# Folding the pooling group projection and its scale into the branch-A weight once per layer, with scratch buffers re-housed to make room

A Trainium2 kernel in raw Bass for eight cores, reviewed for correctness before it was run.

## The reference

~~~python
import jax, jax.numpy as jnp
from jax import lax
import numpy as np
D_MODEL = 1024
BATCH = 8
SEQ = 2048
DEPTH = 4
DEC_BATCH = 128
DEC_SEQ = 8
PAST_LEN = 16384
PAGE_SIZE = 128
POOL_WINDOWS = (2, 4, 8, 16)
N_POOL_GROUPS = len(POOL_WINDOWS)
POOL_GROUP_DIM = D_MODEL // 8
WIDTH_A = N_POOL_GROUPS * POOL_GROUP_DIM
POOL_BUF = max(POOL_WINDOWS) - 1
CHUNK = 128
N_SGU_HEADS = 8
SGU_HEAD_DIM = D_MODEL // N_SGU_HEADS
WIDTH_B = N_SGU_HEADS * SGU_HEAD_DIM
D_FF = 4 * D_MODEL
D_IN = WIDTH_A + 2 * WIDTH_B + 2 * D_MODEL
EPS = 1e-6
kernel_name = "pool_sgu_gated_hybrid_step"
def rmsnorm(x, g):
    xf = x.astype(jnp.float32)
    y = xf * lax.rsqrt(jnp.mean(xf * xf, axis=-1, keepdims=True) + EPS)
    return (y * g.astype(jnp.float32)).astype(x.dtype)
def layernorm(x, g, b):
    xf = x.astype(jnp.float32)
    mu = jnp.mean(xf, axis=-1, keepdims=True)
    xc = xf - mu
    y = xc * lax.rsqrt(jnp.mean(xc * xc, axis=-1, keepdims=True) + EPS)
    return (y * g.astype(jnp.float32) + b.astype(jnp.float32)).astype(x.dtype)
def pool_mixer(a, buf, start_pos, w_pg, pool_scale):
    bsz, t_len, _ = a.shape
    ext = jnp.concatenate([buf, a], axis=1)
    cs = jnp.cumsum(ext.astype(jnp.float32), axis=1)
    cs = jnp.pad(cs, ((0, 0), (1, 0), (0, 0)))
    pos = start_pos + jnp.arange(t_len)
    hi = cs[:, POOL_BUF + 1:POOL_BUF + 1 + t_len]
    means = []
    for g, w in enumerate(POOL_WINDOWS):
        sl = slice(g * POOL_GROUP_DIM, (g + 1) * POOL_GROUP_DIM)
        lo = cs[:, POOL_BUF + 1 - w:POOL_BUF + 1 - w + t_len, sl]
        cnt = jnp.minimum(w, pos + 1).astype(jnp.float32)[None, :, None]
        means.append((hi[..., sl] - lo) / cnt)
    d = (jnp.concatenate(means, axis=-1) - a.astype(jnp.float32)).astype(a.dtype)
    d = d.reshape(bsz, t_len, N_POOL_GROUPS, POOL_GROUP_DIM)
    y = jnp.einsum('btgc,gcd->btgd', d, w_pg).reshape(bsz, t_len, WIDTH_A) * pool_scale
    return y, ext[:, -POOL_BUF:]
def spatial_gating(u, v, w_s, b_s, ln_g, ln_b):
    bsz, t_len, _ = v.shape
    v = layernorm(v, ln_g, ln_b)
    n_chunks = -(-t_len // CHUNK)
    pad = n_chunks * CHUNK - t_len
    vp = jnp.pad(v, ((0, 0), (0, pad), (0, 0))).reshape(bsz, n_chunks, CHUNK, N_SGU_HEADS, SGU_HEAD_DIM)
    mask = jnp.tril(jnp.ones((CHUNK, CHUNK), dtype=bool))
    wm = jnp.where(mask[None], w_s, jnp.zeros((), w_s.dtype))
    s = jnp.einsum('hts,bnshd->bnthd', wm, vp) + b_s.T[None, None, :, :, None]
    s = s.reshape(bsz, n_chunks * CHUNK, WIDTH_B)[:, :t_len]
    return u * s, v
def layer(x, buf, start_pos, w_in, w_pg, pool_scale, w_s, b_s, ln_g, ln_b,
          w_ba, w_bb, w_out, w_up, w_down, g_pre_mix, g_post_mix, g_pre_ffn, g_post_ffn):
    h = rmsnorm(x, g_pre_mix)
    z = h @ w_in
    c0 = WIDTH_A
    c1 = c0 + WIDTH_B
    c2 = c1 + WIDTH_B
    c3 = c2 + D_MODEL
    a, u, v, ga, gb = z[..., :c0], z[..., c0:c1], z[..., c1:c2], z[..., c2:c3], z[..., c3:]
    ya, new_buf = pool_mixer(a, buf, start_pos, w_pg, pool_scale)
    yb, v_rows = spatial_gating(jax.nn.gelu(u), jax.nn.gelu(v), w_s, b_s, ln_g, ln_b)
    m = jax.nn.sigmoid(ga) * (ya @ w_ba) + jax.nn.sigmoid(gb) * (yb @ w_bb)
    x = x + rmsnorm(m @ w_out, g_post_mix)
    f = jnp.square(jax.nn.relu(rmsnorm(x, g_pre_ffn) @ w_up)) @ w_down
    x = x + rmsnorm(f, g_post_ffn)
    return x, new_buf, v_rows
def setup_inputs(seed: int = 0) -> dict:
    key = jax.random.key(seed)
    ks = jax.random.split(key, 24)
    f32 = jnp.float32
    def nrm(k, shape, scale):
        return jax.random.normal(k, shape, f32) * scale
    return {
        "x_prompt": nrm(ks[0], (BATCH, SEQ, D_MODEL), 1.0),
        "x_sample": nrm(ks[1], (DEC_BATCH, DEC_SEQ, D_MODEL), 1.0),
        "state_pool": nrm(ks[2], (DEPTH, DEC_BATCH, POOL_BUF, WIDTH_A), 1.0),
        "w_in": nrm(ks[3], (DEPTH, D_MODEL, D_IN), D_MODEL ** -0.5),
        "w_pool_grp": nrm(ks[4], (DEPTH, N_POOL_GROUPS, POOL_GROUP_DIM, POOL_GROUP_DIM), POOL_GROUP_DIM ** -0.5),
        "pool_scale": 1.0 + nrm(ks[5], (DEPTH, WIDTH_A), 0.1),
        "w_spatial": nrm(ks[6], (DEPTH, N_SGU_HEADS, CHUNK, CHUNK), 0.1),
        "b_spatial": 1.0 + nrm(ks[7], (DEPTH, N_SGU_HEADS, CHUNK), 0.1),
        "ln_v_g": 1.0 + nrm(ks[8], (DEPTH, WIDTH_B), 0.05),
        "ln_v_b": nrm(ks[9], (DEPTH, WIDTH_B), 0.02),
        "w_branch_a": nrm(ks[10], (DEPTH, WIDTH_A, D_MODEL), WIDTH_A ** -0.5),
        "w_branch_b": nrm(ks[11], (DEPTH, WIDTH_B, D_MODEL), WIDTH_B ** -0.5),
        "w_out": nrm(ks[12], (DEPTH, D_MODEL, D_MODEL), D_MODEL ** -0.5),
        "w_up": nrm(ks[13], (DEPTH, D_MODEL, D_FF), D_MODEL ** -0.5),
        "w_down": nrm(ks[14], (DEPTH, D_FF, D_MODEL), D_FF ** -0.5),
        "g_pre_mix": 1.0 + nrm(ks[15], (DEPTH, D_MODEL), 0.05),
        "g_post_mix": 1.0 + nrm(ks[16], (DEPTH, D_MODEL), 0.05),
        "g_pre_ffn": 1.0 + nrm(ks[17], (DEPTH, D_MODEL), 0.05),
        "g_post_ffn": 1.0 + nrm(ks[18], (DEPTH, D_MODEL), 0.05),
    }
def reference(x_prompt, x_sample, state_pool, w_in, w_pool_grp, pool_scale, w_spatial, b_spatial,
              ln_v_g, ln_v_b, w_branch_a, w_branch_b, w_out, w_up, w_down,
              g_pre_mix, g_post_mix, g_pre_ffn, g_post_ffn):
    xp = x_prompt
    xs = x_sample
    buf_p0 = jnp.zeros((xp.shape[0], POOL_BUF, WIDTH_A), xp.dtype)
    pool_p, pool_s, v_s = [], [], []
    for l in range(DEPTH):
        params = (w_in[l], w_pool_grp[l], pool_scale[l], w_spatial[l], b_spatial[l], ln_v_g[l], ln_v_b[l],
                  w_branch_a[l], w_branch_b[l], w_out[l], w_up[l], w_down[l],
                  g_pre_mix[l], g_post_mix[l], g_pre_ffn[l], g_post_ffn[l])
        xp, bp, _ = layer(xp, buf_p0, 0, *params)
        xs, bs, vs = layer(xs, state_pool[l], PAST_LEN, *params)
        pool_p.append(bp)
        pool_s.append(bs)
        v_s.append(vs)
    state_pool_prompt = jnp.stack(pool_p)
    state_pool_sample = jnp.stack(pool_s)
    state_v_sample = jnp.stack(v_s)
    return (xp, xs, state_pool_prompt, state_pool_sample, state_v_sample)
~~~

## The kernel before

This version passed the check below.

Parts that the change does not touch are left out, as marked.

~~~python
import numpy as np
from collections import deque
from contextlib import ExitStack
import concourse.bass as bass
import concourse.mybir as mybir
from concourse.bass_utils import run_bass_kernel_spmd
F32 = mybir.dt.float32
BF16 = mybir.dt.bfloat16
I32 = mybir.dt.int32
AF = mybir.ActivationFunctionType
ALU = mybir.AluOpType
D = 1024
DIN = 4608
DFF = 4096
DEPTH = 4
NCORES = 8
SEQ = 2048
EPS = 1e-6
TMAX = 768
NTOK = SEQ + 128
BLOCKS = [(0, 768, False), (768, 768, False), (1536, 512, True)]
C_A, C_U, C_V, C_GA, C_GB = 0, 512, 1536, 2560, 3584
NSLOT = 4
SLOT_ELEMS = 4096
ROT_BANKS = [0, 1, 2, 3, 4, 5]
AUX_BANKS = [6, 7]
NRING = 24
NX = 6
GRAN = 32
NSG = 5
SAME_ENGINE_SYNC = True
class Sched:
    def __init__(self, nc, es):
        self.nc = nc
        self.es = es
        self.eng = {"pe": nc.tensor, "act": nc.scalar, "dve": nc.vector, "pool": nc.gpsimd, "sp": nc.sync}
        self.sems = {}
        self.val = {}
        self.seen = {e: {} for e in self.eng}
        self.lw = {}
        self.rd = {}
        for e in ("pe", "act", "dve", "pool"):
            self.add_sem(e)
        self.ring = 0
# ... lines 45 to 48 left out
    def add_sem(self, key):
        name = "s_" + "_".join(str(k) for k in (key if isinstance(key, tuple) else (key,)))
        self.sems[key] = self.es.enter_context(self.nc.semaphore(name))
        self.val[key] = 0
    def op(self, eng, reads, writes, emit, semkey=None, inc=1, extra=()):
        e = self.eng[eng]
        own = semkey if semkey is not None else eng
# ... lines 56 to 96 left out
    def finish(self):
        e = self.eng["sp"]
        for i in range(NRING):
            key = ("d", i)
            if self.val[key] > 0:
                e.wait_ge(self.sems[key], self.val[key])
def build():
    nc = bass.Bass("TRN2", target_bir_lowering=False)
    def din(name, shape):
        return nc.dram_tensor(name, shape, F32, kind="ExternalInput").ap()
    def dout(name, shape):
        return nc.dram_tensor(name, shape, F32, kind="ExternalOutput").ap()
# ... lines 109 to 135 left out
    with es:
        S = Sched(nc, es)
        def sb(name, shape, dt):
            return es.enter_context(nc.sbuf_tensor(name, shape, dt))
        hT = sb("hT", [128, 8, NTOK], BF16)
        R = sb("R", [128, 32 * TMAX], BF16)
# ... lines 142 to 145 left out
        grow = [sb(f"grow{i}", [128, 1024], F32) for i in range(2)]
        wslot = [sb(f"wslot{i}", [128, SLOT_ELEMS], BF16) for i in range(NSLOT)]
        AW = 896
        LD = 16
        O_B0, O_B3, O_DT, O_AE = 0, 8 * TMAX, 16 * TMAX, 20 * TMAX
        B0 = R[:, O_B0:O_B0 + 8 * TMAX].rearrange("p (c t) -> p c t", c=8)
        B3 = R[:, O_B3:O_B3 + 8 * TMAX].rearrange("p (i f) -> p i f", f=1024)
        B1 = R[:, O_B3:O_B3 + 8 * TMAX].rearrange("p (c t) -> p c t", c=8)
        dT = R[:, O_DT:O_DT + 4 * TMAX].rearrange("p (g t) -> p g t", g=4)
        aext = R[:, O_AE:O_AE + 8 * AW].bitcast(F32).rearrange("p (g w) -> p g w", g=4)
        B2 = R[:, O_AE:O_AE + 8 * TMAX].rearrange("p (c t) -> p c t", c=8)
        fT = R[:, :].rearrange("p (c t) -> p c t", c=32)
        sgring = [sb(f"sg{i}", [128, 384], BF16) for i in range(NSG)]
        tmpA = [sb(f"tmpA{i}", [128, 400], F32) for i in range(2)]
        tmpB = [sb(f"tmpB{i}", [128, 400], F32) for i in range(2)]
        pcB = sb("pcB", [128, 48], F32)
        wpg = sb("wpg", [128, 4, 128], BF16)
        WmT = sb("WmT", [128, 8, 128], BF16)
        WsT = sb("WsT", [128, 8, 128], BF16)
        Cm = sb("Cm", [128, 8, 128], F32)
        Cs = sb("Cs", [128, 8, 128], F32)
        bb16 = sb("bb16", [128, 1024], BF16)
        ident = sb("ident", [128, 128], F32)
        ident16 = sb("ident16", [128, 128], BF16)
        trilT = sb("trilT", [128, 128], F32)
        bmask = sb("bmask", [128, 128], F32)
        rep16 = sb("rep16", [128, 128], BF16)
        invcnt = sb("invcnt", [128, 4, 15], F32)
        atail = sb("atail", [128, 4, 15], F32)
        t3 = sb("t3", [128, 16], F32)
        t3p = sb("t3p", [128, 16], F32)
        ssq = sb("ssq", [128, 8], F32)
        ssh = [sb(f"ssh{i}", [128, 8], F32) for i in range(2)]
# ... lines 179 to 188 left out
        ps = [es.enter_context(nc.psum_tensor(f"ps{i}", [128, 512], F32)) for i in range(8)]
# ... lines 190 to 194 left out
        def bank():
            return ROT_BANKS[nxt("rot", len(ROT_BANKS))]
        def aux():
            return AUX_BANKS[nxt("aux", len(AUX_BANKS))]
        def alt_eng():
            st["alt"] ^= 1
            return "act" if st["alt"] else "dve"
        def copy_op(eng, reads, writes, out, in_):
            if eng == "act":
                return S.op("act", reads, writes, lambda e: e.activation(out=out, in_=in_, func=AF.Copy))
            return S.op("dve", reads, writes, lambda e: e.tensor_copy(out=out, in_=in_))
        def span(lo, hi):
            return [("R", q) for q in range(lo // GRAN, (hi + GRAN - 1) // GRAN)]
        def chunk(base, c, t0, n):
            return span(base + c * TMAX + t0, base + c * TMAX + t0 + n)
        def chunks(base, cs, t0, n):
            return [k for c in cs for k in chunk(base, c, t0, n)]
        def b3row(i, f0=0, n=1024):
            return span(O_B3 + i * 1024 + f0, O_B3 + i * 1024 + f0 + n)
        def aek(g, lo, hi):
            return span(O_AE + 2 * (g * AW + lo), O_AE + 2 * (g * AW + hi))
        def hk(t0, n):
            return [("hT", t) for t in range(t0 // 128, (t0 + n) // 128)]
        xfree = deque(range(NX))
        def xslot():
            v = xfree.popleft()
            return v, xin[v], ("xin", v)
        def xdone(slot):
            xfree.append(slot[0])
        bgq = deque()
# ... lines 225 to 228 left out
        def tick(weight):
            pace["acc"] += pace["rate"] * weight
            while bgq and pace["acc"] >= 1.0:
                pace["acc"] -= 1.0
                for f in bgq.popleft():
                    f()
        def bg_step():
            for f in bgq.popleft():
                f()
        def drain_bg():
            while bgq:
                for f in bgq.popleft():
                    f()
        class Steps:
            def __init__(self):
                self.at = {}
            def add(self, step, f):
                self.at.setdefault(step, []).append(f)
            def flush(self):
                if self.at:
                    bgq.extend(self.at.get(q, []) for q in range(max(self.at) + 1))
        slab_list = deque()
        sfree = deque(range(NSLOT))
        sready = deque()
        def pump(limit=NSLOT, extra=()):
            while sfree and slab_list and limit > 0:
                limit -= 1
                src_ap, kc, ncols = slab_list.popleft()
                s = sfree.popleft()
                dst = wslot[s][:, 0:kc * ncols].rearrange("p (k n) -> p k n", k=kc)
                S.op("pool", [], [("wslot", s)], lambda e, dst=dst, src_ap=src_ap: e.dma_start(out=dst, in_=src_ap),
                     semkey=("w", s), inc=16, extra=extra)
                sready.append((s, dst))
        def take():
            return sready.popleft()
        def release(slab):
            sfree.append(slab[0])
            pump()
        def wview(w2d, c0, ncols):
            return w2d.rearrange("(k p) n -> p k n", p=128)[:, :, c0:c0 + ncols]
        def lngcol(l, c):
            return pcB[:, l * 8 + c: l * 8 + c + 1]
        def pscol(l, g):
            return pcB[:, 32 + l * 4 + g: 32 + l * 4 + g + 1]
        def x_src(tile):
            return xs if tile == 16 else xp[128 * tile:128 * (tile + 1), :]
        def x_dst(tile):
            return ys if tile == 16 else yp[128 * tile:128 * (tile + 1), :]
        def proj_group(kc, lhs_fn, rhs_fn, reads, N, b=None, start=True, stop=True):
            if b is None:
                b = bank()
            def emit(e):
                last = None
                for k in range(kc):
# ... lines 283 to 303 left out
        def sum_halves(n):
            S.op("dve", [("ssh", h, i) for h in range(2) for i in range(n)], [("ssq", i) for i in range(n)],
                 lambda e: e.tensor_tensor(out=ssq[:, 0:n], in0=ssh[0][:, 0:n], in1=ssh[1][:, 0:n], op=ALU.add))
        def square_acc(i, dst, dkey):
            q = nxt("sqj", 2)
            S.op("act", [("oT", i, 0), ("oT", i, 1)], [("sqj", q), dkey],
                 lambda e: e.activation(out=sqj[q][:, :], in_=oT[:, i, :], func=AF.Square, accum_out=dst))
        def newton(n, akeys, emit_a, dst, dkey):
            S.op("dve", akeys, ["nra"], emit_a)
            ai, ti, yi = (t[:, 0:n].bitcast(I32) for t in (nra, nrt, nry))
# ... lines 314 to 343 left out
        def make_h(i, norm, qh):
# ... lines 345 to 349 left out
            else:
                S.op("dve", okeys + [("grow", 1)], [("htok", qh)],
                     lambda e: e.tensor_tensor(out=htok[qh][:, :], in0=oT[:, i, :], in1=grow[1][:], op=ALU.mult))
        def trans_h(tile, qh, eng="act"):
            b = aux()
            pv = ps[b][:, :].bitcast(BF16).rearrange("p (c t) -> p c t", c=8)
            def emit(e):
                last = None
                for c in range(8):
# ... lines 359 to 371 left out
        def init_steps(tiles):
            P = Steps()
# ... lines 374 to 390 left out
        def boundary_steps(l, kind, tiles, more, pre):
            n = len(tiles)
            P = Steps()
# ... lines 394 to 421 left out
            elif more:
                e = p + 3 + 2 * (n - 1)
                P.add(e + 2, lambda: rsqrt(n, False))
                h_steps(P, e + 4, tiles, True, 2)
            P.flush()
        def prep_steps(l):
            sl = {}
            def ld_wsp():
# ... lines 430 to 432 left out
                S.dma([], [sl["bsb"][2]], sl["bsb"][1][:], b_sp[l:l + 1, :].broadcast_to([128, 1024]))
                sl["bb"] = xslot()
                S.dma([], [sl["bb"][2]], sl["bb"][1][:], ln_b[l:l + 1, :].broadcast_to([128, 1024]))
                sl["wpg"] = xslot()
                S.dma([], [sl["wpg"][2]], sl["wpg"][1][:, 0:512].rearrange("p (g d) -> p g d", g=4), w_pg[l].rearrange("g c d -> c g d"))
            def casts():
                S.op("dve", [sl["wpg"][2]], ["wpg"],
                     lambda e: e.tensor_copy(out=wpg[:].rearrange("p g d -> p (g d)"), in_=sl["wpg"][1][:, 0:512]))
                S.op("dve", [sl["bb"][2]], ["bb16"], lambda e: e.tensor_copy(out=bb16[:], in_=sl["bb"][1][:]))
                xdone(sl["wpg"])
                xdone(sl["bb"])
            def release_stage():
                xdone(sl["wsp"])
                xdone(sl["bsb"])
            def wm(h0):
                b = aux()
                def emit(e):
                    last = None
                    for hh in range(4):
                        last = e.transpose(out=ps[b][:, hh * 128:(hh + 1) * 128],
                                           in_=sl["wsp"][1][:, (h0 + hh) * 128:(h0 + hh + 1) * 128], identity=ident[:])
                    return last
                S.op("pe", [sl["wsp"][2], "ident"], [("ps", b)], emit)
                S.op("dve", [("ps", b), "trilT"], [("WmT", h0)],
                     lambda e: e.tensor_tensor(out=WmT[:, h0:h0 + 4, :], in0=ps[b][:, :].rearrange("p (a t) -> p a t", a=4),
                                               in1=trilT[:].unsqueeze(1).broadcast_to([128, 4, 128]), op=ALU.mult))
            def ws(h0):
                b = aux()
                def emit(e):
                    last = None
                    for hh in range(4):
                        last = e.matmul(ps[b][:, hh * 128:(hh + 1) * 128], lhsT=rep16[:, :],
                                        rhs=WmT[:, h0 + hh, 0:8].unsqueeze(1).broadcast_to([128, 16, 8]), start=True, stop=True)
                    return last
                S.op("pe", [("WmT", h0), "rep16"], [("ps", b)], emit)
                S.op("dve", [("ps", b), "bmask"], [("WsT", h0)],
                     lambda e: e.tensor_tensor(out=WsT[:, h0:h0 + 4, :], in0=ps[b][:, :].rearrange("p (a t) -> p a t", a=4),
                                               in1=bmask[:].unsqueeze(1).broadcast_to([128, 4, 128]), op=ALU.mult))
            def cc(h0, samp):
                b = aux()
                Wt, wkey = (WsT, "WsT") if samp else (WmT, "WmT")
                def emit(e):
                    last = None
                    for hh in range(4):
                        last = e.matmul(ps[b][:, hh * 128:(hh + 1) * 128], lhsT=bb16[:, (h0 + hh) * 128:(h0 + hh + 1) * 128],
                                        rhs=Wt[:, h0 + hh, :], start=True, stop=True)
                    return last
                S.op("pe", [(wkey, h0), "bb16"], [("ps", b)], emit)
                bsb = sl["bsb"][1][:].rearrange("p (h t) -> p h t", h=8)
                if not samp:
                    S.op("dve", [("ps", b), sl["bsb"][2]], [("Cm", h0)],
                         lambda e: e.tensor_tensor(out=Cm[:, h0:h0 + 4, :], in0=ps[b][:, :].rearrange("p (a t) -> p a t", a=4),
                                                   in1=bsb[:, h0:h0 + 4, :], op=ALU.add))
                else:
                    for hh in range(4):
                        S.op("dve", [("ps", b), sl["bsb"][2]], [("Cs", h0)],
                             lambda e, hh=hh: e.tensor_tensor(
                                 out=Cs[:, h0 + hh, :].rearrange("p (q r) -> p q r", r=8),
                                 in0=ps[b][:, hh * 128:(hh + 1) * 128].rearrange("p (q r) -> p q r", r=8),
                                 in1=bsb[:, h0 + hh, 0:8].unsqueeze(1).broadcast_to([128, 16, 8]), op=ALU.add))
            P = Steps()
            if l == 0:
                ld_wsp()
            else:
                P.add(0, ld_wsp)
            P.add(3 if l else 0, casts)
            P.add(4 if l else 1, lambda: wm(0))
            P.add(5 if l else 2, lambda: wm(4))
            P.add(7 if l else 4, lambda: ws(0))
            P.add(8 if l else 5, lambda: ws(4))
            P.add(9 if l else 6, lambda: cc(0, False))
            P.add(10 if l else 7, lambda: cc(4, False))
            P.add(11 if l else 8, lambda: cc(0, True))
            P.add(12 if l else 9, lambda: cc(4, True))
            P.add(12 if l else 9, release_stage)
            P.flush()
        blk_tiles = [list(range(0, 6)), list(range(6, 12)), list(range(12, 17))]
        stg_next = deque()
        def load_state(l):
            slot = xslot()
            view = slot[1][:, :].rearrange("p (a f) -> p a f", a=2)
            for hh in range(2):
                S.dma([], [slot[2]], view[0:120, hh, :], sp_in[l, hh * 120:(hh + 1) * 120, :])
            stg_next.append(slot)
        def mix_phase(l, bi, between=None):
            p0, npr, samp = BLOCKS[bi]
            T = npr + (128 if samp else 0)
            NT = T // 128
            subs = [(0, 384), (384, T - 384)]
            SBASE = LD + npr
            H = p0
            first = l == 0 and bi == 0
            W_A, W_V, W_U, W_GA, W_GB = 1.3, 0.15, 0.15, 0.7, 1.7
# ... lines 526 to 553 left out
            def samp_state():
                for hh in range(2):
                    b = aux()
                    def emit(e, b=b, hh=hh):
                        last = None
                        for g in range(4):
# ... lines 560 to 592 left out
            def a_outputs():
# ... lines 594 to 596 left out
                if samp:
                    b = aux()
                    def emit(e, b=b):
                        last = None
                        for g in range(4):
# ... lines 602 to 621 left out
            def pool_chain(g, seg, ta, tb, tk, t3x, t3k):
# ... lines 623 to 625 left out
                if kind == "p":
                    def E(off, length):
                        return aext[:, g, LD + c0 + off: LD + c0 + off + length]
                    def Tm(t, off, length):
                        return t[:, 15 + off: 15 + off + length]
                    outv = dT[:, g, c0:c0 + L]
                    keys_r = aek(g, c0 + LD - 15, LD + c0 + L)
                    keys_w = chunk(O_DT, g, c0, L)
                else:
                    def E(off, length):
                        return aext[:, g, SBASE:SBASE + 368].rearrange("p (q r) -> p q r", r=23)[
                            :, :, 15 + off:15 + off + length]
                    def Tm(t, off, length):
                        return t[:, 0:368].rearrange("p (q r) -> p q r", r=23)[:, :, 15 + off:15 + off + length]
                    outv = dT[:, g, npr:npr + 128].rearrange("p (q r) -> p q r", r=8)
                    keys_r = aek(g, SBASE, SBASE + 368)
                    keys_w = chunk(O_DT, g, npr, 128)
                lo = -14
                ops.append(lambda lo=lo: S.op("dve", keys_r, [tk[0]],
                           lambda e: e.tensor_tensor(out=Tm(ta, lo, L - lo), in0=E(lo, L - lo), in1=E(lo - 1, L - lo),
                                                     op=ALU.add)))
                cur, oth, ci = ta, tb, 0
                sh = 2
                while sh < w:
                    lo2 = lo + sh
                    ops.append(lambda cur=cur, oth=oth, ci=ci, lo2=lo2, sh=sh: S.op(
                        "dve", [tk[ci]], [tk[1 - ci]],
                        lambda e: e.tensor_tensor(out=Tm(oth, lo2, L - lo2), in0=Tm(cur, lo2, L - lo2),
                                                  in1=Tm(cur, lo2 - sh, L - lo2), op=ALU.add)))
                    lo = lo2
                    cur, oth = oth, cur
                    ci = 1 - ci
                    sh *= 2
                fix = (bi == 0 and kind == "p" and c0 == 0)
                if fix:
                    ops.append(lambda cur=cur, ci=ci: S.op(
                        "dve", [tk[ci], "invcnt"], [t3k],
                        lambda e: e.tensor_tensor(out=t3x[:, 0:15], in0=Tm(cur, 0, 15), in1=invcnt[:, g, :],
                                                  op=ALU.mult)))
                ops.append(lambda cur=cur, ci=ci: S.op(
                    "dve", [tk[ci]] + keys_r, keys_w,
                    lambda e: e.scalar_tensor_tensor(out=outv, in0=Tm(cur, 0, L), scalar=1.0 / w, in1=E(0, L),
                                                     op0=ALU.mult, op1=ALU.subtract)))
                if fix:
                    ops.append(lambda: S.op(
                        "dve", [t3k] + keys_r, keys_w,
                        lambda e: e.tensor_tensor(out=dT[:, g, 0:15], in0=t3x[:, 0:15], in1=E(0, 15),
                                                  op=ALU.subtract)))
                return ops
            def pooling(seg):
                out = []
                for (gA, gB) in ((3, 2), (1, 0)):
                    A = pool_chain(gA, seg, tmpA[0], tmpA[1], [("tmpA", 0), ("tmpA", 1)], t3, "t3")
                    Bc = pool_chain(gB, seg, tmpB[0], tmpB[1], [("tmpB", 0), ("tmpB", 1)], t3p, "t3p")
                    for i in range(max(len(A), len(Bc))):
                        if i < len(A):
                            out.append(A[i])
                        if i < len(Bc):
                            out.append(Bc[i])
                return out
            def u_group(slab, h, n, n0, N):
                sl, sv = slab
                hh = h % 4
                b = proj_group(8, lambda k: sv[:, k, hh * 128:(hh + 1) * 128], lambda k: hT[:, k, H + n0:H + n0 + N],
                               [("wslot", sl)] + hk(H + n0, N), N)
                S.op("act", [("ps", b)], chunk(O_B0, h, n0, N),
                     lambda e: e.activation(out=B0[:, h, n0:n0 + N], in_=ps[b][:, 0:N], func=AF.Gelu_apprx_tanh))
            def v_finish():
                for i in range(NT):
# ... lines 695 to 744 left out
            def pool_ops(k):
                for _ in range(k):
                    if pq:
                        pq.popleft()()
            for half in range(2):
                slab = take()
                for i in range(NT):
                    v_group(slab, half, i)
                    pool_ops(3 if samp else 2)
                    if half == 0 and i == 2:
                        a_outputs()
                    if first:
                        bg_step()
                    else:
                        tick(W_V)
                release(slab)
            pool_ops(len(pq))
            v_finish()
            def wpg_stage(n, n0, N):
                for g in (3, 2, 1, 0):
                    ck = chunk(O_DT, g, n0, N)
                    b = proj_group(1, lambda k: wpg[:, g, :], lambda k: dT[:, g, n0:n0 + N], ["wpg"] + ck, N)
                    S.op("act", [("ps", b), "pcB"], ck,
                         lambda e, b=b, g=g: e.activation(out=dT[:, g, n0:n0 + N], in_=ps[b][:, 0:N], func=AF.Copy,
                                                          scale=pscol(l, g)))
            if l == 0 and bi == 0:
                while not prep_done["v"]:
                    bg_step()
                set_pace(16 * W_U + 16 * W_GA + 15 * W_GB)
            def spatial(h, n, n0, N):
                tiles = list(range(n0 // 128, (n0 + N) // 128))
                b = bank()
                h4 = (h // 4) * 4
                def emit(e):
                    last = None
                    for ti, i in enumerate(tiles):
                        Wt = WsT if (samp and i == NT - 1) else WmT
                        last = e.matmul(ps[b][:, ti * 128:(ti + 1) * 128], lhsT=B3[:, i, h * 128:(h + 1) * 128],
                                        rhs=Wt[:, h, :], start=True, stop=True)
                    return last
                S.op("pe", [k for i in tiles for k in b3row(i, h * 128, 128)] + [("WmT", h4), ("WsT", h4)], [("ps", b)], emit)
                npt = len(tiles) - (1 if (samp and tiles[-1] == NT - 1) else 0)
                if npt > 0:
                    S.op("dve", [("ps", b), ("Cm", h4), "pcB"], [("ps", b)],
                         lambda e: e.scalar_tensor_tensor(
                             out=ps[b][:, 0:npt * 128].rearrange("p (a t) -> p a t", a=npt),
                             in0=ps[b][:, 0:npt * 128].rearrange("p (a t) -> p a t", a=npt),
                             scalar=lngcol(l, h), in1=Cm[:, h, :].unsqueeze(1).broadcast_to([128, npt, 128]),
                             op0=ALU.mult, op1=ALU.add))
                if npt < len(tiles):
                    S.op("dve", [("ps", b), ("Cs", h4), "pcB"], [("ps", b)],
                         lambda e: e.scalar_tensor_tensor(
                             out=ps[b][:, npt * 128:(npt + 1) * 128], in0=ps[b][:, npt * 128:(npt + 1) * 128],
                             scalar=lngcol(l, h), in1=Cs[:, h, :], op0=ALU.mult, op1=ALU.add))
                ck = chunk(O_B0, h, n0, N)
                S.op("dve", [("ps", b)] + ck, ck,
                     lambda e: e.tensor_tensor(out=B0[:, h, n0:n0 + N], in0=B0[:, h, n0:n0 + N],
                                               in1=ps[b][:, 0:N], op=ALU.mult))
            SLAG = 10
            for idx in range(16):
                h, n = idx // 2, idx % 2
                if idx % 8 == 0:
                    slab = take()
                u_group(slab, h, n, *subs[n])
                tick(W_U)
                if idx % 8 == 7:
                    release(slab)
                if samp and idx == SLAG - 1:
                    samp_v()
                if idx in (9, 12):
                    wpg_stage((idx - 9) // 3, *subs[(idx - 9) // 3])
                if idx >= SLAG:
                    spatial((idx - SLAG) // 2, (idx - SLAG) % 2, *subs[(idx - SLAG) % 2])
            jn = [(j, n) for j in range(8) for n in range(2)]
            sgq = {}
            gsl = {}
            def gate(idx, key):
                j, n = jn[idx]
                n0, N = subs[n]
                jj = j % 4
                if idx % 8 == 0:
                    gsl[key] = take()
                sl, sv = gsl[key]
                b = proj_group(8, lambda k: sv[:, k, jj * 128:(jj + 1) * 128], lambda k: hT[:, k, H + n0:H + n0 + N],
                               [("wslot", sl)] + hk(H + n0, N), N)
                q = nxt("sg", NSG)
                sgq[key, idx] = q
                S.op("act", [("ps", b)], [("sg", q)],
                     lambda e: e.activation(out=sgring[q][:, 0:N], in_=ps[b][:, 0:N], func=AF.Sigmoid))
                if idx % 8 == 7:
                    release(gsl[key])
            def branch_a(idx):
                j, n = jn[idx]
                n0, N = subs[n]
                if idx == 0:
                    gsl["ba"] = take()
                sl, sv = gsl["ba"]
                q = sgq["a", idx]
                b = proj_group(4, lambda k: sv[:, k, j * 128:(j + 1) * 128], lambda k: dT[:, k, n0:n0 + N],
                               [("wslot", sl)] + chunks(O_DT, range(4), n0, N), N)
                S.op("dve", [("ps", b), ("sg", q)], chunk(O_AE, j, n0, N),
                     lambda e: e.tensor_tensor(out=B2[:, j, n0:n0 + N], in0=ps[b][:, 0:N], in1=sgring[q][:, 0:N], op=ALU.mult))
                if idx == 15:
                    release(gsl["ba"])
            def branch_b(idx):
                j, n = jn[idx]
                n0, N = subs[n]
                jj = j % 4
                if idx % 8 == 0:
                    gsl["bb"] = take()
                sl, sv = gsl["bb"]
                q = sgq["b", idx]
                b = proj_group(8, lambda k: sv[:, k, jj * 128:(jj + 1) * 128], lambda k: B0[:, k, n0:n0 + N],
                               [("wslot", sl)] + chunks(O_B0, range(8), n0, N), N)
                S.op("dve", [("ps", b), ("sg", q)], [("ps", b)],
                     lambda e: e.tensor_tensor(out=ps[b][:, 0:N], in0=ps[b][:, 0:N], in1=sgring[q][:, 0:N], op=ALU.mult))
                ck = chunk(O_AE, j, n0, N)
                S.op("dve", [("ps", b)] + ck, ck,
                     lambda e: e.tensor_tensor(out=B2[:, j, n0:n0 + N], in0=B2[:, j, n0:n0 + N], in1=ps[b][:, 0:N], op=ALU.add))
                if idx % 8 == 7:
                    release(gsl["bb"])
            rows = None
            for idx in range(18):
                if idx < 16:
                    gate(idx, "a")
                if idx < SLAG:
                    q = 16 - SLAG + idx
                    spatial(q // 2, q % 2, *subs[q % 2])
                if idx >= 2:
                    branch_a(idx - 2)
                    tick(W_GA)
                if samp and idx == 2:
                    rows = samp_out()
            for idx in range(18):
                if idx < 16:
                    gate(idx, "b")
                if idx >= 2:
                    branch_b(idx - 2)
                    tick(W_GB)
                if samp and idx == 4:
                    samp_out2(rows)
            drain_bg()
# ... lines 887 to 896 left out
        def ffn_phase(l, bi):
            p0, npr, samp = BLOCKS[bi]
            T = npr + (128 if samp else 0)
            NT = T // 128
            subs = [(0, 384), (384, T - 384)]
            H = p0
# ... lines 903 to 955 left out
            for half in range(2):
                banks = [bank() for _ in range(NT)]
                for ks in range(4):
# ... lines 959 to 966 left out
                    for i in range(NT):
                        proj_group(8, lambda k: fT[:, ks * 8 + k, i * 128:(i + 1) * 128], lambda k: sv[:, k, :],
                                   [("wslot", sl)] + chunks(0, range(ks * 8, ks * 8 + 8), i * 128, 128), 512,
                                   b=banks[i], start=(ks == 0), stop=(ks == 3))
                        if half == 0 and ks < 3:
                            tick(1.35)
                        if ks == 3:
                            if final and half == 1:
                                evict_out(banks[i], i, half, lambda: finish_scale(i))
                                if i > 0:
                                    finish_tile(i - 1)
                            else:
                                evict_out(banks[i], i, half)
                    release(slab)
            if final:
                finish_tile(NT - 1)
        for l in range(DEPTH):
            w_in_l = w_in[l]
            for bi in range(3):
                for c0 in (C_A, C_V, C_V + 512, C_U, C_U + 512, C_GA):
                    slab_list.append((wview(w_in_l, c0, 512), 8, 512))
                slab_list.append((wview(w_ba[l], 0, 1024), 4, 1024))
                slab_list.append((wview(w_in_l, C_GA + 512, 512), 8, 512))
                for half in range(2):
                    slab_list.append((wview(w_in_l, C_GB + 512 * half, 512), 8, 512))
                    slab_list.append((wview(w_bb[l], 512 * half, 512), 8, 512))
                for half in range(2):
                    slab_list.append((wview(w_out[l], 512 * half, 512), 8, 512))
            for bi in range(3):
                for s8 in range(8):
                    slab_list.append((wview(w_up[l], 512 * s8, 512), 8, 512))
                for half in range(2):
                    for ks in range(4):
                        slab_list.append((wview(w_down[l, 1024 * ks:1024 * (ks + 1), :], 512 * half, 512), 8, 512))
        def first_x(i, after=()):
            S.dma(list(after), [("oT", i, 0), ("oT", i, 1)], oT[:, i, :], x_src(i))
        S.op("dve", [], ["nra"], lambda e: e.memset(nra[:, :], 1.0))
        S.op("act", ["nra"], ["nrt"], lambda e: e.activation(out=nrt[:, :], in_=nra[:, :], func=AF.Ln))
        first_x(0)
        gz, ez = xslot(), xslot()
# ... lines 1007 to 1009 left out
        S.op("dve", [], [ez[2]], lambda e: e.memset(ez[1][0:1, 0:128], 1.0))
        S.dma([], ["ident"], ident[:], c_ident)
        row_now[1] = (0, 0)
        for half in range(2):
            b = bank()
            S.op("pe", [gz[2], ez[2]], [("ps", b)],
                 lambda e: e.matmul(ps[b][:, 0:512], lhsT=ez[1][:, 0:128], rhs=gz[1][:, half * 512:(half + 1) * 512],
                                    start=True, stop=True))
# ... lines 1018 to 1059 left out
        S.op("dve", [rpk], ["rep16"], lambda e: e.tensor_copy(out=rep16[:], in_=rp[:, 0:128]))
        xdone(rp_slot)
        pst_slot = xslot()
        _, pst, pstk = pst_slot
        S.dma([], [pstk], pst[0:32, 0:128], ln_g.rearrange("l (c p) -> (l c) p", p=128))
        S.dma([], [pstk], pst[32:48, 0:128], pool_scale.rearrange("l (c p) -> (l c) p", p=128))
        prep_done = {"v": False}
        def pcb():
            b = aux()
            S.op("pe", [pstk, "ident"], [("ps", b)],
                 lambda e: e.transpose(out=ps[b][:, 0:48], in_=pst[0:48, 0:128], identity=ident[0:48, 0:48]))
            S.op("dve", [("ps", b)], ["pcB"], lambda e: e.tensor_copy(out=pcB[:], in_=ps[b][:, 0:48]))
            xdone(pst_slot)
        def mark():
            prep_done["v"] = True
        bgq.append([pcb])
        prep_steps(0)
        bgq.append([mark])
        init_steps(blk_tiles[1])
        init_steps(blk_tiles[2])
        for l in range(DEPTH):
            for bi in range(3):
                mix_phase(l, bi, second_part if l == 0 and bi == 0 else None)
                boundary_steps(l, 0, blk_tiles[bi], True, 2 if bi > 0 else 5)
            for bi in range(3):
                if bi == 0 and l + 1 < DEPTH:
                    prep_steps(l + 1)
                ffn_phase(l, bi)
                if l < DEPTH - 1 or bi < 2:
                    boundary_steps(l, 1, blk_tiles[bi], l < DEPTH - 1, 5)
        drain_bg()
        S.finish()
    return nc
_CONSTS = None
def _consts():
    global _CONSTS
    if _CONSTS is None:
# ... lines 1097 to 1107 left out
        _CONSTS = dict(c_ident=ident, c_tril=tril, c_bmask=bmask, c_rep=rep, c_invcnt=invcnt)
    return _CONSTS
_NC = None
def kernel(x_prompt, x_sample, state_pool, w_in, w_pool_grp, pool_scale, w_spatial, b_spatial,
# ... lines 1112 to 1115 left out
    if _NC is None:
        _NC = build()
# ... lines 1118 to 1141 left out
~~~

## The change

The pooling branch applies a 128×128 group matrix, a per-channel scale and then `w_branch_a`, all linear, so the change multiplies them once per layer into a bf16 weight `Wf` and applies `Wf` directly to `dT`. This removes `wpg_stage` from every block and loads the `w_ba` slab only in block 0 of each layer. To pay for the 8 KiB per partition of `Wf`, the pooling scratch moves into the tail of `R` and into the sigmoid ring, and the bf16 copy of `ln_b` moves into the unused half of the `wpg` staging slot. Slabs gain a key so that `w_ba` can be taken by name.

~~~diff
--- before.py
+++ after.py
@@ -26,9 +26,9 @@
 AUX_BANKS = [6, 7]
 NRING = 24
 NX = 6
 GRAN = 32
-NSG = 5
+NSG = 6
 SAME_ENGINE_SYNC = True
 class Sched:
     def __init__(self, nc, es):
         self.nc = nc
@@ -154,18 +154,20 @@
         dT = R[:, O_DT:O_DT + 4 * TMAX].rearrange("p (g t) -> p g t", g=4)
         aext = R[:, O_AE:O_AE + 8 * AW].bitcast(F32).rearrange("p (g w) -> p g w", g=4)
         B2 = R[:, O_AE:O_AE + 8 * TMAX].rearrange("p (c t) -> p c t", c=8)
         fT = R[:, :].rearrange("p (c t) -> p c t", c=32)
-        sgring = [sb(f"sg{i}", [128, 384], BF16) for i in range(NSG)]
-        tmpA = [sb(f"tmpA{i}", [128, 400], F32) for i in range(2)]
-        tmpB = [sb(f"tmpB{i}", [128, 400], F32) for i in range(2)]
+        sgt = sb("sgt", [128, NSG * 384], BF16)
+        sgring = [sgt[:, i * 384:(i + 1) * 384] for i in range(NSG)]
+        O_TA = O_AE + 8 * AW
+        tmpA = [R[:, O_TA + i * 800:O_TA + (i + 1) * 800].bitcast(F32) for i in range(2)]
+        tmpB = [sgt[:, i * 1152:i * 1152 + 800].bitcast(F32) for i in range(2)]
         pcB = sb("pcB", [128, 48], F32)
-        wpg = sb("wpg", [128, 4, 128], BF16)
+        wpgT = sb("wpgT", [128, 4, 128], BF16)
+        Wf = sb("Wf", [128, 4, 1024], BF16)
         WmT = sb("WmT", [128, 8, 128], BF16)
         WsT = sb("WsT", [128, 8, 128], BF16)
         Cm = sb("Cm", [128, 8, 128], F32)
         Cs = sb("Cs", [128, 8, 128], F32)
-        bb16 = sb("bb16", [128, 1024], BF16)
         ident = sb("ident", [128, 128], F32)
         ident16 = sb("ident16", [128, 128], BF16)
         trilT = sb("trilT", [128, 128], F32)
         bmask = sb("bmask", [128, 128], F32)
@@ -252,16 +254,19 @@
         sready = deque()
         def pump(limit=NSLOT, extra=()):
             while sfree and slab_list and limit > 0:
                 limit -= 1
-                src_ap, kc, ncols = slab_list.popleft()
+                src_ap, kc, ncols, key = slab_list.popleft()
                 s = sfree.popleft()
                 dst = wslot[s][:, 0:kc * ncols].rearrange("p (k n) -> p k n", k=kc)
                 S.op("pool", [], [("wslot", s)], lambda e, dst=dst, src_ap=src_ap: e.dma_start(out=dst, in_=src_ap),
                      semkey=("w", s), inc=16, extra=extra)
-                sready.append((s, dst))
-        def take():
-            return sready.popleft()
+                sready.append((s, dst, key))
+        def take(key=None):
+            q = next(q for q in range(len(sready)) if sready[q][2] == key)
+            s, dst, _ = sready[q]
+            del sready[q]
+            return s, dst
         def release(slab):
             sfree.append(slab[0])
             pump()
         def wview(w2d, c0, ncols):
@@ -435,16 +440,30 @@
                 S.dma([], [sl["bb"][2]], sl["bb"][1][:], ln_b[l:l + 1, :].broadcast_to([128, 1024]))
                 sl["wpg"] = xslot()
                 S.dma([], [sl["wpg"][2]], sl["wpg"][1][:, 0:512].rearrange("p (g d) -> p g d", g=4), w_pg[l].rearrange("g c d -> c g d"))
             def casts():
-                S.op("dve", [sl["wpg"][2]], ["wpg"],
-                     lambda e: e.tensor_copy(out=wpg[:].rearrange("p g d -> p (g d)"), in_=sl["wpg"][1][:, 0:512]))
-                S.op("dve", [sl["bb"][2]], ["bb16"], lambda e: e.tensor_copy(out=bb16[:], in_=sl["bb"][1][:]))
-                xdone(sl["wpg"])
+                sl["b16"] = sl["wpg"][1][:, 512:1024].bitcast(BF16)
+                S.op("dve", [sl["bb"][2]], ["bb16", sl["wpg"][2]],
+                     lambda e: e.tensor_copy(out=sl["b16"], in_=sl["bb"][1][:]))
                 xdone(sl["bb"])
+            def group_linear():
+                b = aux()
+                def emit(e):
+                    last = None
+                    for g in range(4):
+                        last = e.transpose(out=ps[b][:, g * 128:(g + 1) * 128], in_=sl["wpg"][1][:, g * 128:(g + 1) * 128],
+                                           identity=ident[:])
+                    return last
+                S.op("pe", [sl["wpg"][2], "ident"], [("ps", b)], emit)
+                for g in range(4):
+                    S.op("act", [("ps", b), "pcB"], [("wpgT", g)],
+                         lambda e, g=g: e.activation(out=wpgT[:, g, :], in_=ps[b][:, g * 128:(g + 1) * 128], func=AF.Copy,
+                                                     scale=pscol(l, g)))
             def release_stage():
                 xdone(sl["wsp"])
                 xdone(sl["bsb"])
+                xdone(sl["wpg"])
+                prep_done["v"] = True
             def wm(h0):
                 b = aux()
                 def emit(e):
                     last = None
@@ -473,12 +492,12 @@
                 Wt, wkey = (WsT, "WsT") if samp else (WmT, "WmT")
                 def emit(e):
                     last = None
                     for hh in range(4):
-                        last = e.matmul(ps[b][:, hh * 128:(hh + 1) * 128], lhsT=bb16[:, (h0 + hh) * 128:(h0 + hh + 1) * 128],
+                        last = e.matmul(ps[b][:, hh * 128:(hh + 1) * 128], lhsT=sl["b16"][:, (h0 + hh) * 128:(h0 + hh + 1) * 128],
                                         rhs=Wt[:, h0 + hh, :], start=True, stop=True)
                     return last
-                S.op("pe", [(wkey, h0), "bb16"], [("ps", b)], emit)
+                S.op("pe", [(wkey, h0), "bb16", sl["wpg"][2]], [("ps", b)], emit)
                 bsb = sl["bsb"][1][:].rearrange("p (h t) -> p h t", h=8)
                 if not samp:
                     S.op("dve", [("ps", b), sl["bsb"][2]], [("Cm", h0)],
                          lambda e: e.tensor_tensor(out=Cm[:, h0:h0 + 4, :], in0=ps[b][:, :].rearrange("p (a t) -> p a t", a=4),
@@ -494,18 +513,19 @@
             if l == 0:
                 ld_wsp()
             else:
                 P.add(0, ld_wsp)
-            P.add(3 if l else 0, casts)
-            P.add(4 if l else 1, lambda: wm(0))
-            P.add(5 if l else 2, lambda: wm(4))
-            P.add(7 if l else 4, lambda: ws(0))
-            P.add(8 if l else 5, lambda: ws(4))
-            P.add(9 if l else 6, lambda: cc(0, False))
-            P.add(10 if l else 7, lambda: cc(4, False))
-            P.add(11 if l else 8, lambda: cc(0, True))
-            P.add(12 if l else 9, lambda: cc(4, True))
-            P.add(12 if l else 9, release_stage)
+            P.add(6 if l else 0, casts)
+            P.add(7 if l else 1, lambda: wm(0))
+            P.add(8 if l else 2, lambda: wm(4))
+            P.add(10 if l else 4, lambda: ws(0))
+            P.add(11 if l else 5, lambda: ws(4))
+            P.add(12 if l else 6, lambda: cc(0, False))
+            P.add(13 if l else 7, lambda: cc(4, False))
+            P.add(14 if l else 8, lambda: cc(0, True))
+            P.add(15 if l else 9, lambda: cc(4, True))
+            P.add(15 if l else 9, release_stage)
+            P.add(12 if l else 9, group_linear)
             P.flush()
         blk_tiles = [list(range(0, 6)), list(range(6, 12)), list(range(12, 17))]
         stg_next = deque()
         def load_state(l):
@@ -640,17 +660,17 @@
                     outv = dT[:, g, npr:npr + 128].rearrange("p (q r) -> p q r", r=8)
                     keys_r = aek(g, SBASE, SBASE + 368)
                     keys_w = chunk(O_DT, g, npr, 128)
                 lo = -14
-                ops.append(lambda lo=lo: S.op("dve", keys_r, [tk[0]],
+                ops.append(lambda lo=lo: S.op("dve", keys_r, tk[0],
                            lambda e: e.tensor_tensor(out=Tm(ta, lo, L - lo), in0=E(lo, L - lo), in1=E(lo - 1, L - lo),
                                                      op=ALU.add)))
                 cur, oth, ci = ta, tb, 0
                 sh = 2
                 while sh < w:
                     lo2 = lo + sh
                     ops.append(lambda cur=cur, oth=oth, ci=ci, lo2=lo2, sh=sh: S.op(
-                        "dve", [tk[ci]], [tk[1 - ci]],
+                        "dve", tk[ci], tk[1 - ci],
                         lambda e: e.tensor_tensor(out=Tm(oth, lo2, L - lo2), in0=Tm(cur, lo2, L - lo2),
                                                   in1=Tm(cur, lo2 - sh, L - lo2), op=ALU.add)))
                     lo = lo2
                     cur, oth = oth, cur
@@ -658,13 +678,13 @@
                     sh *= 2
                 fix = (bi == 0 and kind == "p" and c0 == 0)
                 if fix:
                     ops.append(lambda cur=cur, ci=ci: S.op(
-                        "dve", [tk[ci], "invcnt"], [t3k],
+                        "dve", tk[ci] + ["invcnt"], [t3k],
                         lambda e: e.tensor_tensor(out=t3x[:, 0:15], in0=Tm(cur, 0, 15), in1=invcnt[:, g, :],
                                                   op=ALU.mult)))
                 ops.append(lambda cur=cur, ci=ci: S.op(
-                    "dve", [tk[ci]] + keys_r, keys_w,
+                    "dve", tk[ci] + keys_r, keys_w,
                     lambda e: e.scalar_tensor_tensor(out=outv, in0=Tm(cur, 0, L), scalar=1.0 / w, in1=E(0, L),
                                                      op0=ALU.mult, op1=ALU.subtract)))
                 if fix:
                     ops.append(lambda: S.op(
@@ -674,10 +694,10 @@
                 return ops
             def pooling(seg):
                 out = []
                 for (gA, gB) in ((3, 2), (1, 0)):
-                    A = pool_chain(gA, seg, tmpA[0], tmpA[1], [("tmpA", 0), ("tmpA", 1)], t3, "t3")
-                    Bc = pool_chain(gB, seg, tmpB[0], tmpB[1], [("tmpB", 0), ("tmpB", 1)], t3p, "t3p")
+                    A = pool_chain(gA, seg, tmpA[0], tmpA[1], [span(O_TA, O_TA + 800), span(O_TA + 800, O_TA + 1600)], t3, "t3")
+                    Bc = pool_chain(gB, seg, tmpB[0], tmpB[1], [[("sg", 0), ("sg", 1), ("sg", 2)], [("sg", 3), ("sg", 4), ("sg", 5)]], t3p, "t3p")
                     for i in range(max(len(A), len(Bc))):
                         if i < len(A):
                             out.append(A[i])
                         if i < len(Bc):
@@ -753,21 +773,15 @@
                     pool_ops(3 if samp else 2)
                     if half == 0 and i == 2:
                         a_outputs()
                     if first:
-                        bg_step()
+                        if not prep_done["v"]:
+                            bg_step()
                     else:
                         tick(W_V)
                 release(slab)
             pool_ops(len(pq))
             v_finish()
-            def wpg_stage(n, n0, N):
-                for g in (3, 2, 1, 0):
-                    ck = chunk(O_DT, g, n0, N)
-                    b = proj_group(1, lambda k: wpg[:, g, :], lambda k: dT[:, g, n0:n0 + N], ["wpg"] + ck, N)
-                    S.op("act", [("ps", b), "pcB"], ck,
-                         lambda e, b=b, g=g: e.activation(out=dT[:, g, n0:n0 + N], in_=ps[b][:, 0:N], func=AF.Copy,
-                                                          scale=pscol(l, g)))
             if l == 0 and bi == 0:
                 while not prep_done["v"]:
                     bg_step()
                 set_pace(16 * W_U + 16 * W_GA + 15 * W_GB)
@@ -800,8 +814,22 @@
                 S.op("dve", [("ps", b)] + ck, ck,
                      lambda e: e.tensor_tensor(out=B0[:, h, n0:n0 + N], in0=B0[:, h, n0:n0 + N],
                                                in1=ps[b][:, 0:N], op=ALU.mult))
             SLAG = 10
+            fold_slab = {}
+            def fold(q):
+                g, half = q // 2, q % 2
+                if q == 0:
+                    fold_slab["s"] = take("ba")
+                ks, kv = fold_slab["s"]
+                b = aux()
+                S.op("pe", [("wpgT", g), ("wslot", ks)], [("ps", b)],
+                     lambda e: e.matmul(ps[b][:, 0:512], lhsT=wpgT[:, g, :], rhs=kv[:, g, half * 512:(half + 1) * 512],
+                                        start=True, stop=True))
+                copy_op("act" if half else "dve", [("ps", b)], [("Wf", g, half)], Wf[:, g, half * 512:(half + 1) * 512],
+                        ps[b][:, 0:512])
+                if q == 7:
+                    release(fold_slab["s"])
             for idx in range(16):
                 h, n = idx // 2, idx % 2
                 if idx % 8 == 0:
                     slab = take()
@@ -810,10 +838,10 @@
                 if idx % 8 == 7:
                     release(slab)
                 if samp and idx == SLAG - 1:
                     samp_v()
-                if idx in (9, 12):
-                    wpg_stage((idx - 9) // 3, *subs[(idx - 9) // 3])
+                if bi == 0 and idx >= 10:
+                    fold(idx - 10)
                 if idx >= SLAG:
                     spatial((idx - SLAG) // 2, (idx - SLAG) % 2, *subs[(idx - SLAG) % 2])
             jn = [(j, n) for j in range(8) for n in range(2)]
             sgq = {}
@@ -835,18 +863,13 @@
                     release(gsl[key])
             def branch_a(idx):
                 j, n = jn[idx]
                 n0, N = subs[n]
-                if idx == 0:
-                    gsl["ba"] = take()
-                sl, sv = gsl["ba"]
                 q = sgq["a", idx]
-                b = proj_group(4, lambda k: sv[:, k, j * 128:(j + 1) * 128], lambda k: dT[:, k, n0:n0 + N],
-                               [("wslot", sl)] + chunks(O_DT, range(4), n0, N), N)
+                b = proj_group(4, lambda k: Wf[:, k, j * 128:(j + 1) * 128], lambda k: dT[:, k, n0:n0 + N],
+                               [("Wf", g, j // 4) for g in range(4)] + chunks(O_DT, range(4), n0, N), N)
                 S.op("dve", [("ps", b), ("sg", q)], chunk(O_AE, j, n0, N),
                      lambda e: e.tensor_tensor(out=B2[:, j, n0:n0 + N], in0=ps[b][:, 0:N], in1=sgring[q][:, 0:N], op=ALU.mult))
-                if idx == 15:
-                    release(gsl["ba"])
             def branch_b(idx):
                 j, n = jn[idx]
                 n0, N = subs[n]
                 jj = j % 4
@@ -866,8 +889,10 @@
             rows = None
             for idx in range(18):
                 if idx < 16:
                     gate(idx, "a")
+                if bi == 0 and idx < 2:
+                    fold(6 + idx)
                 if idx < SLAG:
                     q = 16 - SLAG + idx
                     spatial(q // 2, q % 2, *subs[q % 2])
                 if idx >= 2:
@@ -982,23 +1007,23 @@
                 finish_tile(NT - 1)
         for l in range(DEPTH):
             w_in_l = w_in[l]
             for bi in range(3):
-                for c0 in (C_A, C_V, C_V + 512, C_U, C_U + 512, C_GA):
-                    slab_list.append((wview(w_in_l, c0, 512), 8, 512))
-                slab_list.append((wview(w_ba[l], 0, 1024), 4, 1024))
-                slab_list.append((wview(w_in_l, C_GA + 512, 512), 8, 512))
+                for c0 in (C_A, C_V, C_V + 512, C_U, C_U + 512, C_GA, C_GA + 512):
+                    slab_list.append((wview(w_in_l, c0, 512), 8, 512, None))
+                    if bi == 0 and c0 == C_U + 512:
+                        slab_list.append((wview(w_ba[l], 0, 1024), 4, 1024, "ba"))
                 for half in range(2):
-                    slab_list.append((wview(w_in_l, C_GB + 512 * half, 512), 8, 512))
-                    slab_list.append((wview(w_bb[l], 512 * half, 512), 8, 512))
+                    slab_list.append((wview(w_in_l, C_GB + 512 * half, 512), 8, 512, None))
+                    slab_list.append((wview(w_bb[l], 512 * half, 512), 8, 512, None))
                 for half in range(2):
-                    slab_list.append((wview(w_out[l], 512 * half, 512), 8, 512))
+                    slab_list.append((wview(w_out[l], 512 * half, 512), 8, 512, None))
             for bi in range(3):
                 for s8 in range(8):
-                    slab_list.append((wview(w_up[l], 512 * s8, 512), 8, 512))
+                    slab_list.append((wview(w_up[l], 512 * s8, 512), 8, 512, None))
                 for half in range(2):
                     for ks in range(4):
-                        slab_list.append((wview(w_down[l, 1024 * ks:1024 * (ks + 1), :], 512 * half, 512), 8, 512))
+                        slab_list.append((wview(w_down[l, 1024 * ks:1024 * (ks + 1), :], 512 * half, 512), 8, 512, None))
         def first_x(i, after=()):
             S.dma(list(after), [("oT", i, 0), ("oT", i, 1)], oT[:, i, :], x_src(i))
         S.op("dve", [], ["nra"], lambda e: e.memset(nra[:, :], 1.0))
         S.op("act", ["nra"], ["nrt"], lambda e: e.activation(out=nrt[:, :], in_=nra[:, :], func=AF.Ln))
@@ -1069,13 +1094,10 @@
             S.op("pe", [pstk, "ident"], [("ps", b)],
                  lambda e: e.transpose(out=ps[b][:, 0:48], in_=pst[0:48, 0:128], identity=ident[0:48, 0:48]))
             S.op("dve", [("ps", b)], ["pcB"], lambda e: e.tensor_copy(out=pcB[:], in_=ps[b][:, 0:48]))
             xdone(pst_slot)
-        def mark():
-            prep_done["v"] = True
         bgq.append([pcb])
         prep_steps(0)
-        bgq.append([mark])
         init_steps(blk_tiles[1])
         init_steps(blk_tiles[2])
         for l in range(DEPTH):
             for bi in range(3):
~~~

## The check

The check is the build for the chip, then a run in the instruction-level simulator with its race detector on. The run must end, and the outputs must be finite and agree with the reference within bounds. The ways it can end:

A. it passes
B. a data race: two accesses to the same memory (SBUF, PSUM or DRAM) that nothing orders, a PSUM bank conflict among them
C. a semaphore race: a wait that different increments can meet, or an increment or clear that is not ordered with a wait and can change what the wait sees
D. deadlock or hang: instructions wait on each other for ever, whether the build finds the cycle, the simulator stops, or the run times out
E. NaN or inf turns up in an output or on the way
F. wrong values: finite, but they differ from the reference by more than the check allows
G. a read of memory that was never written or still holds another tile's data, or an access out of bounds
H. the build refuses the kernel: no space, an operand or instruction that the hardware rules do not allow, or a check of the builder such as low-precision accumulation
I. the chip stops the program with an error

## The review, before the run

**Algebra and layout.** The staged group matrix is `[c, g, d]`. `group_linear` transposes each 128×128 block to `[d, c]` and scales partition d by `pscol(l, g)`, which is `pool_scale[g*128+d]`. `fold` uses `lhsT=wpgT[:, g, :]` and `rhs=kv[:, g, ...]`, both with d on partitions, giving `Wf[c, g, n]`. `branch_a` contracts c against `dT`. This matches (d·Wpg·scale)·Wba. One bf16 rounding of `Wf` replaces the rounding of `ya`, so the error is of similar size.

**Slab order.** With four slots, block 0 loads A, V0, V1, U0, then U1, ba, GA0, GA1 as slots free. At idx 8 U1 is held and ba, GA0, GA1 are ready, so `take("ba")` at idx 10 finds its entry. U1's release at 15 brings GB0. `gate(0)` takes GA0 while ba is still held. `fold(7)` releases ba and pumps bb0. Later unkeyed takes run GA1, GB0, bb0, GB1, bb1, as consumed. Blocks 1 and 2 have no ba entry.

**Fold completeness.** idx 10..15 give `fold(0..5)`, and gate idx 0 and 1 give `fold(6)` and `fold(7)`. `branch_a(0)` is emitted at idx 2. Its reads `("Wf", g, j // 4)` match the 512-column halves. Blocks 1 and 2 reuse `Wf`; the next layer's overwrite waits through the same keys.

**tmpA in `R`.** `O_TA` is 15360+7168=22528, and the end is 24128, below 24576. `B2` ends at 21504 and `aext` at 22528, so only `fT` shares the range. Boundaries 22528, 23328 and 24128 are multiples of `GRAN`, so the spans are exact and use the same `("R", q)` keys as the FFN.

**tmpB in `sgt`.** Elements 0–800 touch ring entries 0–2; 1152–1952 touch 3–5. The six listed keys cover them. `pool_ops(len(pq))` empties pooling before the gates begin. The widest fp32 access is 15+384=399 of 400. Bitcast offsets are 4-byte aligned.

**The shared `wpg` staging slot.** `casts` writes fp32 columns 512–1023 as 1024 bf16 values and names the slot key as written, so DVE first waits for the DMA. `group_linear` then waits on DVE, which carries the DMA ordering with it. `cc` reads the slot key, so a later load into the slot waits for PE.

**Release before use at layer 0.** Step 9 lists `release_stage` before `group_linear`, so the slot returns to `xfree` before it is read. Both run in the same `for f in bgq.popleft()` list with no `xslot()` between them, so PE's read is registered before any new writer is emitted. In later layers the read is at step 12 and the release at 15.

**Slot count and prep completion.** Prep takes four of six staging slots; holding `wpg` longer leaves three held after `casts`. The background queue is FIFO, so boundary or init steps do not interleave with prep. At layer 0, pcb plus ten steps is 11 calls in 12 V iterations, after which `prep_done` stops them. `while not prep_done["v"]` covers any shortfall. `pcb` precedes the use of `pcB`.

**PSUM.** `fold` and `group_linear` use `aux()` banks keyed by `("ps", b)`. Each fp32 output is 512 columns, exactly the 2 KiB bank described in the Trainium skill's PSUM page. The reader is emitted immediately after the writer.

**Deadlock.** Every new wait refers to an operation emitted earlier, and a slot's next weight load follows its registered readers.

**Least trust: SBUF space.** Added per partition: `Wf` 8192 B and a ring larger by 768 B. Removed: both scratch pairs at 6400 B and `bb16` at 2048 B. The net is +512 B. A sum of the visible buffers, with guesses for the hidden ones, is around 211–212 KB against about 208 KiB (212,992 B) usable. It is tight but appears to fit. The second doubt is a hidden use of `tmpA` or `bb16` under an old key; nothing visible suggests one.

Chances: A 0.86, B 0.03, C 0.01, D 0.01, E 0.01, F 0.02, G 0.01, H 0.05, I 0.00.

Forecast: A

## The result

The version passed the check. It also gave the right result on a Trainium2 chip.

## Why

The run passed, and the chip agreed. The argument below comes from the code. No run with a part left out is shown, so every "would have" here is not run.

**Scratch in `R`.** `O_TA = O_AE + 8 * AW` is 15360 + 7168 = 22528, where `aext` ends. The two halves of `tmpA` end at 24128, inside the 24576 elements of `R`. `B2` ends at 21504, so no other printed view used in mixing covers these bytes. In the FFN `fT` covers them. Both sides name them through `("R", q)`: the pool chain passes `span(O_TA, O_TA + 800)`, and the down projection reads `chunks(0, ...)`. Keeping the old `("tmpA", 0)` name would have left the scheduler no direct dependency between late FFN reads and the next mixing phase's pool writes; any order would have rested on other paths, such as the one through `aext`.

**Scratch in the sigmoid ring.** `tmpB` covers elements 0–799 and 1152–1951 of `sgt`, inside ring entries 0–2 and 3–5. The chains name all six `("sg", i)` keys. `NSG = 6` makes the second half fit: six entries give 2304 elements. With five the tile would end at 1920 and the second half would overrun it. Keys alone would not protect a pool sum if a sigmoid were emitted between its write and its read; `pool_ops(len(pq))` empties the queue before the gates.

**The shared staging slot.** `sl["b16"]` is the upper half of the `wpg` slot, while `group_linear` reads the lower half. `casts` lists the slot key as written, so DVE waits for the load, and `group_linear` then waits for DVE. `cc` lists `sl["wpg"][2]` among its reads. In layers after the first this matters most: `group_linear` is at step 12, but the last `cc` and `release_stage` are at step 15. Without that read key, a new load into the slot would have had no direct dependency on that last `cc`; any order would have rested on other paths, such as the one through the `bsb` slot. In layer 0, `release_stage` precedes `group_linear` in the same step's list. No `xslot()` call stands between them, so the read is recorded before any new writer.

**Folded weight.** `fold(0)` to `fold(5)` run at idx 10 to 15. `fold(6)` and `fold(7)` run at idx 0 and 1 of the gate loop. `branch_a(0)` is first emitted at idx 2. Its reads, `[("Wf", g, j // 4) for g in range(4)]`, match the two 512-column halves that `fold` writes. An even-numbered fold, which writes half 0, moved past idx 2 would have been emitted after a reader; the odd-numbered ones are first read by `branch_a(8)` at idx 10. No key can order a read behind a write emitted later.

**Slab supply.** The `"ba"` entry is listed only when `bi == 0`, and `fold` runs only when `bi == 0`. Listing it in every block would leave two untaken slabs per layer holding slots, so the four slots would run short within two layers.

**Algebra.** `wpgT` holds d on partitions, so `scale=pscol(l, g)` scales the right index. The matmul contracts d against the rows of `w_ba`. Nothing nonlinear lies between the group matrix, the scale and `w_branch_a`, so the fold is exact apart from rounding.

**Space.** The change adds 8192 + 768 bytes per partition and removes 6400 + 2048, a net 512. The build accepted it.

The evidence does not settle how much space is left or how far the numbers stay from the bound. The printed lines also do not show what finishes `prep_steps(l + 1)` before the next layer's mixing. Its steps after the load moved three later, and `fold` now depends on it through `wpgT`; the pass shows it is met here.

## On a chip

The version gave the right result on a Trainium2 chip, so correctness there was observed, though neither the number of chip runs nor any timing is shown. A simulator pass alone would not establish this. Separately, the Trainium skill's PSUM page says `has_written` bits persist from earlier kernels on a core. In the new fold that concern is answered by the code, because each fold matmul carries `start=True, stop=True`.

## The review in hindsight

The forecast was right. The deciding step was matching each moved buffer's byte range to the keys it now uses: "Boundaries 22528, 23328 and 24128 are multiples of `GRAN`" for `R`, the six ring keys for `sgt`, and "`cc` reads the slot key" for the staging slot. The trip count for `fold` against `branch_a` closed the other main risk.

Two places were thinner than they read. "Every new wait refers to an operation emitted earlier" was stated in general rather than worked out. For layers after the first, the review never asked what makes the later-moved prep steps finish before the next mixing phase, although `fold` would silently use the old `wpgT` if they did not. The part of the code that would answer this is not fully printed.

The space total leaned on guesses for unprinted buffers, which the review said. Only the net of 512 bytes was firm.

## What to carry to other kernels

When scratch moves into a buffer that another phase uses, compute its exact range and give it the same dependency keys as that phase; then check that no foreign write is emitted between a scratch write and its read. When a staging slot holds a second value, list the slot key on every reader of that value, because the last reader decides when the slot may be loaded again. When work is hoisted to once per layer, count that the last producer is emitted before the first consumer, and make the supply list and the consumer share the same condition.
